# # Rank offset for selected tokens in the MoE routing (NOSLOT) and the row selection of the overflow loop

A Trainium2 kernel in Tile, reviewed for correctness before it was run.

## The reference

~~~python
import math
import jax, jax.numpy as jnp
from jax import lax
import numpy as np
D_MODEL = 1024
BATCH = 1
SEQ = 256
DEPTH = 2
N_MIXERS = 2
N_CONV_LAYERS = (DEPTH + 1) // 2
N_ATTN_LAYERS = DEPTH // 2
CONV_CH = D_MODEL
CONV_WIDTH = 31
DA_HEADS = D_MODEL // 128
DA_HEAD_DIM = 64
DA_V_DIM = 2 * DA_HEAD_DIM
ROPE_DIM = DA_HEAD_DIM // 4
ROPE_THETA = 500000.0
Q_BLOCK = 128
N_GROUPS = 4
EXPERTS_PER_GROUP = 8
N_EXPERTS = N_GROUPS * EXPERTS_PER_GROUP
TOP_K_IN_GROUP = 2
D_EXPERT = D_MODEL // 4
PLE_DIM = 256
EPS = 1e-6
kernel_name = "hybrid_conformer_diffattn_hmoe"
def rms_norm(x, g):
    xf = x.astype(jnp.float32)
    y = xf * lax.rsqrt(jnp.mean(xf * xf, axis=-1, keepdims=True) + EPS)
    return (y * g.astype(jnp.float32)).astype(x.dtype)
def layer_norm(x, g, b):
    xf = x.astype(jnp.float32)
    mu = jnp.mean(xf, axis=-1, keepdims=True)
    var = jnp.mean(jnp.square(xf - mu), axis=-1, keepdims=True)
    y = (xf - mu) * lax.rsqrt(var + EPS)
    return (y * g.astype(jnp.float32) + b.astype(jnp.float32)).astype(x.dtype)
def conformer_conv(h, w_pw1, b_pw1, w_dw, b_dw, ln_g, ln_b, w_pw2, b_pw2):
    u = h @ w_pw1 + b_pw1
    a, g = jnp.split(u, 2, axis=-1)
    v = a * jax.nn.sigmoid(g)
    v = lax.conv_general_dilated(
        v, w_dw[:, None, :], window_strides=(1,),
        padding=[(CONV_WIDTH - 1, 0)],
        dimension_numbers=("NWC", "WIO", "NWC"),
        feature_group_count=CONV_CH) + b_dw
    v = jax.nn.silu(layer_norm(v, ln_g, ln_b))
    return v @ w_pw2 + b_pw2
def rope_tables(positions):
    inv_freq = ROPE_THETA ** (-jnp.arange(0, ROPE_DIM, 2, dtype=jnp.float32) / ROPE_DIM)
    ang = positions.astype(jnp.float32)[..., None] * inv_freq
    return jnp.cos(ang)[:, :, None, None, :], jnp.sin(ang)[:, :, None, None, :]
def partial_rope(x, cos, sin):
    half = ROPE_DIM // 2
    x1 = x[..., :half].astype(jnp.float32)
    x2 = x[..., half:ROPE_DIM].astype(jnp.float32)
    rot = jnp.concatenate([x1 * cos - x2 * sin, x2 * cos + x1 * sin], axis=-1)
    return jnp.concatenate([rot.astype(x.dtype), x[..., ROPE_DIM:]], axis=-1)
def diff_attention(h, cos, sin, w_qkv, lam_params, subln_g, w_o, lam_init):
    B, S, _ = h.shape
    qkv = h @ w_qkv
    nq = DA_HEADS * 2 * DA_HEAD_DIM
    q = qkv[..., :nq].reshape(B, S, DA_HEADS, 2, DA_HEAD_DIM)
    k = qkv[..., nq:2 * nq].reshape(B, S, DA_HEADS, 2, DA_HEAD_DIM)
    v = qkv[..., 2 * nq:].reshape(B, S, DA_HEADS, DA_V_DIM)
    q = partial_rope(q, cos, sin)
    k = partial_rope(k, cos, sin)
    lp = lam_params.astype(jnp.float32)
    lam = jnp.exp(jnp.sum(lp[0] * lp[1])) - jnp.exp(jnp.sum(lp[2] * lp[3])) + lam_init
    scale = DA_HEAD_DIM ** -0.5
    neg = jnp.finfo(jnp.float32).min
    outs = []
    for blk in range(S // Q_BLOCK):
        q0 = blk * Q_BLOCK
        kend = q0 + Q_BLOCK
        qb = q[:, q0:kend]
        kb = k[:, :kend]
        vb = v[:, :kend]
        s = jnp.einsum("bqhcd,bkhcd->bhcqk", qb, kb).astype(jnp.float32) * scale
        mask = (q0 + jnp.arange(Q_BLOCK))[:, None] >= jnp.arange(kend)[None, :]
        a = jax.nn.softmax(jnp.where(mask, s, neg), axis=-1)
        wgt = (a[:, :, 0] - lam * a[:, :, 1]).astype(vb.dtype)
        outs.append(jnp.einsum("bhqk,bkhd->bqhd", wgt, vb))
    o = jnp.concatenate(outs, axis=1)
    o = rms_norm(o, subln_g) * (1.0 - lam_init)
    return o.reshape(B, S, DA_HEADS * DA_V_DIM) @ w_o
def hier_moe(h, w_rg, b_rg, w_re, b_re, w_gate, w_up, w_down):
    gl = (h @ w_rg).astype(jnp.float32) + b_rg
    g_idx = jnp.argmax(gl, axis=-1)
    g_oh = jax.nn.one_hot(g_idx, N_GROUPS, dtype=jnp.float32)
    g_w = jnp.sum(jax.nn.softmax(gl, axis=-1) * g_oh, axis=-1, keepdims=True)
    el = jnp.einsum("bsd,gde->bsge", h, w_re).astype(jnp.float32) + b_re
    el_sel = jnp.einsum("bsge,bsg->bse", el, g_oh)
    top_v, top_i = lax.top_k(el_sel, TOP_K_IN_GROUP)
    top_w = jax.nn.softmax(top_v, axis=-1) * g_w
    e_oh = jax.nn.one_hot(top_i, EXPERTS_PER_GROUP, dtype=jnp.float32)
    within = jnp.sum(e_oh * top_w[..., None], axis=-2)
    combine = (g_oh[..., :, None] * within[..., None, :]).astype(h.dtype)
    out = jnp.zeros_like(h)
    for g in range(N_GROUPS):
        hg = jnp.einsum("bsd,edf->bsef", h, w_gate[g])
        ug = jnp.einsum("bsd,edf->bsef", h, w_up[g])
        act = jax.nn.silu(hg) * ug * combine[:, :, g, :, None]
        out = out + jnp.einsum("bsef,efd->bsd", act, w_down[g])
    return out
def setup_inputs(seed: int = 0) -> dict:
    key = jax.random.key(seed)
    ks = iter(jax.random.split(key, 40))
    nrm = lambda shape, scale: jax.random.normal(next(ks), shape, jnp.float32) * scale
    gain = lambda shape: 1.0 + nrm(shape, 0.02)
    D, C = D_MODEL, CONV_CH
    nc, na = N_CONV_LAYERS, N_ATTN_LAYERS
    nq = DA_HEADS * 2 * DA_HEAD_DIM
    G, E, F = N_GROUPS, EXPERTS_PER_GROUP, D_EXPERT
    x = jax.random.normal(next(ks), (BATCH, SEQ, D), jnp.float32)
    p = jax.random.normal(next(ks), (DEPTH, BATCH, SEQ, PLE_DIM), jnp.float32)
    offs = jax.random.randint(next(ks), (BATCH, 1), 0, 1024, dtype=jnp.int32)
    positions = offs + jnp.arange(SEQ, dtype=jnp.int32)[None, :]
    return {
        "x": x, "p": p, "positions": positions,
        "norm_mix": gain((DEPTH, D)), "norm_ffn": gain((DEPTH, D)),
        "conv_w_pw1": nrm((nc, D, 2 * C), D ** -0.5), "conv_b_pw1": nrm((nc, 2 * C), 0.01),
        "conv_w_dw": nrm((nc, CONV_WIDTH, C), CONV_WIDTH ** -0.5), "conv_b_dw": nrm((nc, C), 0.01),
        "conv_ln_g": gain((nc, C)), "conv_ln_b": nrm((nc, C), 0.01),
        "conv_w_pw2": nrm((nc, C, D), C ** -0.5), "conv_b_pw2": nrm((nc, D), 0.01),
        "da_w_qkv": nrm((na, D, 2 * nq + DA_HEADS * DA_V_DIM), D ** -0.5),
        "da_lambda": nrm((na, 4, DA_HEAD_DIM), 0.1),
        "da_subln": gain((na, DA_V_DIM)),
        "da_w_o": nrm((na, DA_HEADS * DA_V_DIM, D), (DA_HEADS * DA_V_DIM) ** -0.5),
        "moe_w_rg": nrm((DEPTH, D, G), D ** -0.5), "moe_b_rg": nrm((DEPTH, G), 0.01),
        "moe_w_re": nrm((DEPTH, G, D, E), D ** -0.5), "moe_b_re": nrm((DEPTH, G, E), 0.01),
        "moe_w_gate": nrm((DEPTH, G, E, D, F), D ** -0.5),
        "moe_w_up": nrm((DEPTH, G, E, D, F), D ** -0.5),
        "moe_w_down": nrm((DEPTH, G, E, F, D), F ** -0.5),
        "ple_norm": gain((DEPTH, D)),
        "ple_w_gate": nrm((DEPTH, D, D), D ** -0.5),
        "ple_w_proj": nrm((DEPTH, PLE_DIM, D), PLE_DIM ** -0.5),
        "final_norm": gain((D,)),
    }
def reference(x, p, positions, norm_mix, norm_ffn,
              conv_w_pw1, conv_b_pw1, conv_w_dw, conv_b_dw, conv_ln_g, conv_ln_b,
              conv_w_pw2, conv_b_pw2,
              da_w_qkv, da_lambda, da_subln, da_w_o,
              moe_w_rg, moe_b_rg, moe_w_re, moe_b_re, moe_w_gate, moe_w_up, moe_w_down,
              ple_norm, ple_w_gate, ple_w_proj, final_norm):
    cos, sin = rope_tables(positions)
    for i in range(DEPTH):
        j = i // N_MIXERS
        h = rms_norm(x, norm_mix[i])
        if i % N_MIXERS == 0:
            y = conformer_conv(h, conv_w_pw1[j], conv_b_pw1[j], conv_w_dw[j], conv_b_dw[j],
                               conv_ln_g[j], conv_ln_b[j], conv_w_pw2[j], conv_b_pw2[j])
        else:
            lam_init = 0.8 - 0.6 * math.exp(-0.3 * i)
            y = diff_attention(h, cos, sin, da_w_qkv[j], da_lambda[j], da_subln[j],
                               da_w_o[j], lam_init)
        x = x + y
        h = rms_norm(x, norm_ffn[i])
        x = x + hier_moe(h, moe_w_rg[i], moe_b_rg[i], moe_w_re[i], moe_b_re[i],
                         moe_w_gate[i], moe_w_up[i], moe_w_down[i])
        gate = jax.nn.sigmoid(rms_norm(x, ple_norm[i]) @ ple_w_gate[i])
        x = x + gate * (p[i] @ ple_w_proj[i])
    return rms_norm(x, final_norm)
_drawn_inputs = setup_inputs
def setup_inputs(seed=0):
    import zlib
    import numpy as np
    out = dict(_drawn_inputs(seed))
    spreads = {}
    factors = {'conv_b_pw1': 3.712,
     'conv_ln_b': 3.168,
     'da_subln': 9.274,
     'moe_b_rg': 6.031,
     'ple_norm': 22.809,
     'final_norm': 9.678}
    for name, (base, spread) in spreads.items():
        noise = np.random.default_rng([zlib.crc32(name.encode()), seed]).standard_normal(out[name].shape)
        drawn = base * np.exp(spread * noise) if base else spread * noise
        out[name] = __import__('jax').numpy.asarray(drawn.astype(out[name].dtype))
    for name, factor in factors.items():
        out[name] = (out[name] * factor).astype(out[name].dtype)
    return out
~~~

## The kernel before

This version gave wrong values:

~~~text
output 0 (1, 256, 1024): relative error 3.277e-01 (under 2e-2 is asked for); farthest at (0, 217, 863): 25.302989959716797 for 7.8023505210876465
~~~

Parts that the change does not touch are left out, as marked.

~~~python
import math
from contextlib import ExitStack
import numpy as np
import concourse.bass as bass
import concourse.tile as tile
from concourse import mybir
from concourse._compat import with_exitstack
F32 = mybir.dt.float32
F32R = mybir.dt.float32r
BF16 = mybir.dt.bfloat16
I32 = mybir.dt.int32
AF = mybir.ActivationFunctionType
ALU = mybir.AluOpType
AX = mybir.AxisListType
P = 128
T = 256
D = 1024
NC8 = 8
NE = 32
NG = 4
EPG = 8
F = 256
CAP = 64
GBUF = 5
NBUF = 4
POOL_TAPS = 11
OBLK = 128
TAPS = 31
NH = 8
HD = 64
EPS = 1e-6
NOSLOT = 512.0
BIG = 3.0e38
def dram(t, offset, ap):
    return bass.AP(tensor=t.tensor, offset=t.offset + offset, ap=ap)
@with_exitstack
def kernel_body(
    ctx: ExitStack, tc: tile.TileContext,
    x_in, p_in, positions, norm_mix, norm_ffn,
    conv_w_pw1, conv_b_pw1, conv_w_dw, conv_b_dw, conv_ln_g, conv_ln_b, conv_w_pw2, conv_b_pw2,
    da_w_qkv, da_lambda, da_subln, da_w_o,
    moe_w_rg, moe_b_rg, moe_w_re, moe_b_re, moe_w_gate, moe_w_up, moe_w_down,
    ple_norm, ple_w_gate, ple_w_proj, final_norm, out, dbg=None,
):
    nc = tc.nc
    dbg = dbg or {}
    ctx.enter_context(tc.manual_schedule())
    const = ctx.enter_context(tc.tile_pool(name="const", bufs=1))
    ring = ctx.enter_context(tc.tile_pool(name="ring", bufs=1))
    small = ctx.enter_context(tc.tile_pool(name="small", bufs=1))
    psum = ctx.enter_context(tc.tile_pool(name="psum", bufs=1, space=bass.MemoryType.PSUM))
    def ps_a(name="psa"):
        return psum.tile([P, 512], F32, tag="a", name=name, bufs=2)
    def ps_b(name="psb"):
        return psum.tile([P, 512], F32, tag="b", name=name, bufs=2)
    def ps_d(name="psd"):
        return psum.tile([P, 2, 512], F32, tag="d", name=name, bufs=2)
    def slot():
        return ring.tile([P, 4096], F32, tag="g", name="gslot", bufs=GBUF)
    def load_pw1(jj):
        v = slot().rearrange("p (s c n) -> p s c n", s=2, c=8)
        for s in range(2):
            nc.sync.dma_start(v[:, s], dram(conv_w_pw1, s * D + jj * 256,
                                            [[8 * 2 * D, P], [2 * D, 8], [1, 256]]))
        return v
    def load_rows(w, off):
        ts = []
        for s in range(2):
            v = slot().rearrange("p (c n) -> p c n", c=4)
            for k in range(2):
                nc.sync.dma_start(v[:, 2 * k:2 * k + 2],
                                  dram(w, off + (s * 4 + k * 2) * P * D, [[D, P], [P * D, 2], [1, D]]))
            ts.append(v)
        return ts
    def load_expert(i, e):
        gu = slot().rearrange("p (s c n) -> p s c n", s=2, c=8)
        dn = ring.tile([P, 2, D], F32, tag="n", name="nslot", bufs=NBUF)
        b = (i * NE + e) * D * F
        for s, w in ((0, moe_w_gate), (1, moe_w_up)):
            nc.sync.dma_start(gu[:, s], dram(w, b, [[8 * F, P], [F, 8], [1, F]]))
        nc.sync.dma_start(dn, dram(moe_w_down, b, [[2 * D, P], [D, 2], [1, D]]))
        return gu, dn
    def load_qkv(cols):
        v = slot().rearrange("p (c n) -> p c n", c=8)
        n0 = 0
        for c0, n in cols:
            nc.sync.dma_start(v[:, :, n0:n0 + n], dram(da_w_qkv, c0, [[3 * D, P], [P * 3 * D, 8], [1, n]]))
            n0 += n
        return v
    def load_qk(s):
        return load_qkv(((s * 256, 256), (D + s * 256, 256)))
    def load_v(n):
        return load_qkv(((2 * D + n * 512, 512),))
    def load_proj(i):
        wp = ring.tile([P, 2, D], F32, tag="n", name="wproj", bufs=NBUF)
        nc.sync.dma_start(wp, dram(ple_w_proj, i * 256 * D, [[2 * D, P], [D, 2], [1, D]]))
        return wp
    x = const.tile([P, 2, D], F32, name="x")
    for tt in range(2):
        nc.sync.dma_start(x[:, tt], dram(x_in, tt * P * D, [[D, P], [1, D]]))
    pw1 = [load_pw1(0), load_pw1(1)]
    gains = const.tile([P, 3, 8], F32, name="gains")
    for n, (g, i) in enumerate(((norm_mix, 0), (norm_ffn, 0), (norm_ffn, 1))):
        nc.scalar.dma_start(gains[:, n], dram(g, i * D, [[8, P], [1, 8]]))
    vrow = const.tile([65, P], F32, name="vrow")
    nc.scalar.dma_start(vrow[0:16], dram(conv_b_pw1, 0, [[P, 16], [1, P]]))
    nc.scalar.dma_start(vrow[16:24], dram(conv_b_dw, 0, [[P, 8], [1, P]]))
    nc.scalar.dma_start(vrow[24:32], dram(conv_ln_g, 0, [[P, 8], [1, P]]))
    nc.scalar.dma_start(vrow[32:40], dram(conv_ln_b, 0, [[P, 8], [1, P]]))
    for n, (g, i) in enumerate(((ple_norm, 0), (norm_mix, 1), (ple_norm, 1))):
        nc.scalar.dma_start(vrow[40 + 8 * n:48 + 8 * n], dram(g, i * D, [[P, 8], [1, P]]))
    nc.scalar.dma_start(vrow[64:65], dram(da_subln, 0, [[P, 1], [1, P]]))
    iot = const.tile([P, P], F32, name="iot")
    nc.gpsimd.iota(iot, pattern=[[1, P]], base=0, channel_multiplier=-1,
                   allow_small_or_imprecise_dtypes=True)
    mhalf = const.tile([P, 2], F32, name="mhalf")
    nc.gpsimd.memset(mhalf, -0.5)
    ident = const.tile([P, P], F32, name="ident")
    nc.vector.tensor_scalar(ident, iot, 0.0, None, op0=ALU.is_equal)
    before = const.tile([P, P], BF16, name="before")
    nc.vector.tensor_scalar(before, iot, 0.0, None, op0=ALU.is_gt)
    off_bf = const.tile([P, P], BF16, name="off_bf")
    nc.vector.tensor_scalar(off_bf, ident, -NOSLOT, None, op0=ALU.mult)
    before_off = const.tile([P, P], BF16, name="before_off")
    nc.vector.tensor_add(before_off, before, off_bf)
    ones_bf = const.tile([P, P], BF16, name="ones_bf")
    nc.vector.memset(ones_bf, 1.0)
    ones_row = const.tile([1, P], F32, name="ones_row")
    nc.vector.memset(ones_row, 1.0)
    ones_col = const.tile([P, 1], F32, name="ones_col")
    nc.vector.memset(ones_col, 1.0)
    mean_mat = const.tile([P, P], F32, name="mean_mat")
    nc.vector.memset(mean_mat, 1.0 / D)
    slot_row = const.tile([P, CAP], F32, name="slot_row")
    slot_col = const.tile([P, 1], F32, name="slot_col")
    group_row = const.tile([P, NE], F32, name="group_row")
    iota_x = const.tile([P, NE], F32, name="iota_x")
    spread = const.tile([NE, NE // 2, P], BF16, name="spread")
    def late_constants(pool):
        nc.gpsimd.iota(slot_row, pattern=[[1, CAP]], base=-int(NOSLOT), channel_multiplier=0,
                       allow_small_or_imprecise_dtypes=True)
        for h in range(2):
            nc.gpsimd.iota(slot_col[h * CAP:(h + 1) * CAP], pattern=[[0, 1]], base=-int(NOSLOT),
                           channel_multiplier=1, allow_small_or_imprecise_dtypes=True)
        nc.gpsimd.iota(group_row, pattern=[[1, NG], [0, EPG]], base=0, channel_multiplier=0,
                       allow_small_or_imprecise_dtypes=True)
        nc.gpsimd.iota(iota_x, pattern=[[1, NE]], base=0, channel_multiplier=0,
                       allow_small_or_imprecise_dtypes=True)
        spread_i = pool.tile([NE, NE * CAP], F32, name="spread_i")
        nc.gpsimd.iota(spread_i, pattern=[[1, NE], [0, CAP]], base=0, channel_multiplier=-1,
                       allow_small_or_imprecise_dtypes=True)
        nc.gpsimd.tensor_scalar(spread.rearrange("p a b -> p (a b)"), spread_i, 0.0, None, op0=ALU.is_equal)
    vT = const.tile([P, 65], F32, name="vT")
# ... lines 154 to 156 left out
    def rstd_of(ss, n, scale, name):
        r = small.tile([P, n], F32, tag="rstd" + name, name="rstd", bufs=2)
        nc.gpsimd.tensor_scalar(r, ss, scale, EPS, op0=ALU.mult, op1=ALU.add)
        nc.gpsimd.tensor_tensor(r, r, mhalf[:, 0:n], op=ALU.pow)
        return r
    def token_rstd(pool, tt):
        sq = pool.tile([P, D], F32, tag="sq", name="sq", bufs=1)
        ss = small.tile([P, 1], F32, tag="ss", name="ss", bufs=2)
# ... lines 165 to 179 left out
    with tc.tile_pool(name="conv", bufs=1) as cp:
        b2row = cp.tile([1, D], F32, name="b2row")
        nc.scalar.dma_start(b2row, dram(conv_b_pw2, 0, [[D, 1], [1, D]]))
        wdw = cp.tile([TAPS, D], F32, name="wdw")
        nc.scalar.dma_start(wdw, dram(conv_w_dw, 0, [[D, TAPS], [1, D]]))
        wT = cp.tile([P, 8, TAPS + 1], F32, name="wT")
# ... lines 186 to 192 left out
        vp = cp.tile([P, 8, T + TAPS - 1], F32, name="vp")
        nc.gpsimd.memset(vp[:, :, 0:TAPS - 1], 0.0)
        hT = cp.tile([P, 8, T], F32, name="hT")
        xn = cp.tile([P, 2, 8, P], F32, name="xn")
# ... lines 197 to 203 left out
        acc = cp.tile([P, 8, T], F32, name="acc")
        NV = TAPS - POOL_TAPS
        pend = {}
        def glu(j, pa, pg):
            sg = cp.tile([P, T], F32, tag="sg", name="sg", bufs=2)
            nc.scalar.activation(sg, pg, AF.Sigmoid, bias=vT[:, 8 + j:9 + j])
            nc.vector.scalar_tensor_tensor(vp[:, j, TAPS - 1:], pa, vT[:, j:j + 1], sg,
                                           op0=ALU.add, op1=ALU.mult)
        def pool_taps(j):
            part = cp.tile([P, T], F32, tag="part", name="part", bufs=2)
            prev = None
            for k in range(NV, TAPS):
                pr = cp.tile([P, T], F32, tag="prod", name="prod", bufs=4)
                nc.scalar.activation(pr, vp[:, j, k:k + T], AF.Copy, scale=wT[:, j, k:k + 1])
                if prev is not None:
                    nc.gpsimd.tensor_tensor(part, prev, pr, op=ALU.add)
                    prev = part
                else:
                    prev = pr
            return part
        def vector_taps(j):
            pc = ps_b("chain").rearrange("p (s t) -> p s t", s=2)
            nc.vector.tensor_scalar(pc[:, 0], vp[:, j, 0:T], wT[:, j, 0:1], vT[:, 16 + j:17 + j],
                                    op0=ALU.mult, op1=ALU.add)
            nc.vector.tensor_scalar(pc[:, 1], vp[:, j, 1:1 + T], wT[:, j, 1:2], None, op0=ALU.mult)
            for k in range(2, NV):
                nc.vector.scalar_tensor_tensor(pc[:, k % 2], vp[:, j, k:k + T], wT[:, j, k:k + 1], pc[:, k % 2],
                                               op0=ALU.mult, op1=ALU.add)
            return pc
        def join(j):
            part, pc = pend.pop(j)
            nc.vector.tensor_tensor(part, pc[:, 0], part, op=ALU.add)
            nc.vector.tensor_tensor(acc[:, j], pc[:, 1], part, op=ALU.add)
        for jj in range(4):
            if jj + 2 < 4:
# ... lines 239 to 258 left out
        sq = cp.tile([P, 8, T], F32, name="sqc")
        for j in range(8):
            nc.vector.tensor_tensor(acc[:, j], acc[:, j], pmean[:, 0, 0:T], op=ALU.subtract)
            nc.scalar.activation(sq[:, j], acc[:, j], AF.Square)
        pv = ps_d("pvar")
# ... lines 264 to 267 left out
        var = small.tile([P, 2], F32, name="var")
# ... lines 269 to 290 left out
    def moe(i, between):
        with tc.tile_pool(name=f"moe{i}", bufs=1) as mp:
            xh = mp.tile([P, 2, 8, P], F32R, name="xh")
            xl = mp.tile([P, 2, 8, P], F32R, name="xl")
            wgt_hl = mp.tile([P, 2, NE, 2], F32R, name="wgt_hl")
            sr = mp.tile([P, 2, NE], F32, name="sr")
            srT = mp.tile([NE, T], BF16, name="srT")
            wgt = mp.tile([P, 2, NE], F32, name="wgt")
            cnt = mp.tile([P, NE], F32, name="cnt")
            with tc.tile_pool(name=f"route{i}", bufs=1) as rp:
                rg = rp.tile([P, 8, NG], F32, name="rg")
                nc.scalar.dma_start(rg, dram(moe_w_rg, i * D * NG, [[8 * NG, P], [NG, 8], [1, NG]]))
                re = rp.tile([P, NG, 8, EPG], F32, name="re")
                nc.scalar.dma_start(re, dram(moe_w_re, i * NG * D * EPG,
                                             [[8 * EPG, P], [D * EPG, NG], [1, 8 * EPG]]))
                brow = rp.tile([P, NG + NE], F32, name="brow")
                nc.scalar.dma_start(brow[:, 0:NG], dram(moe_b_rg, i * NG, [[0, P], [1, NG]]))
                nc.scalar.dma_start(brow[:, NG:], dram(moe_b_re, i * NE, [[0, P], [1, NE]]))
                hT = rp.tile([P, 8, T], F32, name="hT")
                logit = rp.tile([P, 2, NE + 8], F32, name="logit")
# ... lines 311 to 324 left out
                def small_tiles(shape, dt, name):
                    return [rp.tile(shape, dt, name=f"{name}{tt}") for tt in both]
# ... lines 327 to 333 left out
                selb = rp.tile([P, 2, NE], BF16, name="selb")
                for tt in both:
                    nc.vector.scalar_tensor_tensor(logit[:, tt, NE:NE + NG], lg[:, tt, NE:], rs[tt], brow[:, 0:NG],
                                                   op0=ALU.mult, op1=ALU.add)
                    nc.vector.scalar_tensor_tensor(logit[:, tt, 0:NE], lg[:, tt, 0:NE], rs[tt], brow[:, NG:],
                                                   op0=ALU.mult, op1=ALU.add)
                for tt in both:
                    nc.vector.max(g8[tt], logit[:, tt, NE:])
# ... lines 342 to 371 left out
                for tt in both:
                    xv = x[:, tt].rearrange("t (q c) -> t c q", c=8)
                    nc.scalar.activation(xh[:, tt], xv, AF.Copy, scale=rs[tt])
                    nc.vector.scalar_tensor_tensor(xl[:, tt], xv, rs[tt], xh[:, tt].bitcast(F32), op0=ALU.mult,
                                                   op1=ALU.subtract)
                ng = small_tiles([P, 1], F32, "ng")
                gz = small_tiles([P, 1], F32, "gz")
# ... lines 379 to 387 left out
                for tt in both:
                    nc.vector.scalar_tensor_tensor(w1[tt], e2[tt], 1.0, gz[tt], op0=ALU.add, op1=ALU.mult)
                for tt in both:
                    nc.vector.reciprocal(w1[tt], w1[tt])
# ... lines 392 to 395 left out
                for tt in both:
                    nc.vector.scalar_tensor_tensor(wgt[:, tt], oh1[tt], w1[tt], oh2[tt], op0=ALU.mult, op1=ALU.add)
                nc.vector.tensor_copy(wgt_hl[:, :, :, 0], wgt)
                nc.vector.tensor_tensor(wgt_hl[:, :, :, 1], wgt, wgt_hl[:, :, :, 0].bitcast(F32),
                                        op=ALU.subtract)
                nc.vector.tensor_copy(cnt, pcn[:, 0:NE])
            g_ffn = gains[:, 1 + i]
            with tc.tile_pool(name=f"exp{i}", bufs=1) as ep:
                Ss, hgs, wcols, gus, acts, acTs, dns, sts, wts = {}, {}, {}, {}, {}, {}, {}, {}, {}
                def spots(q):
                    S = ep.tile([P, 2, 4, CAP], F32R, tag="S", name="S", bufs=2)
# ... lines 407 to 411 left out
                def dispatch(q, half):
                    S = Ss[q]
                    if half == 0:
                        for u in range(2):
                            hgs[2 * q + u] = ep.tile([P, 8, 2 * CAP], F32, tag="hg", name="hg", bufs=3)
# ... lines 417 to 433 left out
                def slots(u):
                    S = Ss[u // 2]
# ... lines 436 to 442 left out
                    wc = ep.tile([P, 1], F32, tag="wc", name="wc", bufs=3)
                    for h in range(2):
                        nc.vector.tensor_reduce(wc[h * 64:(h + 1) * 64],
                                                pw[h * 64:(h + 1) * 64, 256 + 2 * h:258 + 2 * h],
                                                axis=AX.X, op=ALU.add)
                    wcols[u] = wc
                    st = ep.tile([P, T], F32R, tag="st", name="st", bufs=4)
# ... lines 450 to 460 left out
                def finish_up(u):
                    ps = gus.pop(u)
                    sg = ep.tile([P, F], F32, tag="sg", name="sg", bufs=2)
                    nc.scalar.activation(sg, ps[:, 0:F], AF.Silu)
                    a = ep.tile([P, F], F32, tag="a", name="a", bufs=2)
                    nc.vector.scalar_tensor_tensor(a, sg, wcols.pop(u), ps[:, F:2 * F], op0=ALU.mult, op1=ALU.mult)
                    acts[u] = a
                def turn(u):
# ... lines 469 to 473 left out
                    aT = ep.tile([P, 2, P], F32, tag="aT", name="aT", bufs=2)
                    nc.scalar.activation(aT.rearrange("p c s -> p (c s)"), pt[:, 0:256], AF.Copy)
                    acTs[u] = aT
                def down(u):
                    aT = acTs.pop(u)
                    pd = ps_d()
                    dh = ep.tile([P, 2, 512], F32R, tag="dh", name="dh", bufs=1)
                    dl = ep.tile([P, 2, 512], F32R, tag="dl", name="dl", bufs=1)
                    for k in range(2):
                        for c in range(2):
                            for h in range(2):
                                nc.tensor.matmul(pd[h * 64:(h + 1) * 64, k],
                                                 aT[:, c, h * 64:(h + 1) * 64],
                                                 wts[2 * u + h][1][:, c, k * 512:(k + 1) * 512],
                                                 start=(c == 0), stop=(c == 1))
                        nc.scalar.activation(dh[:, k], pd[:, k], AF.Copy)
                        nc.vector.tensor_tensor(dl[:, k], pd[:, k], dh[:, k].bitcast(F32), op=ALU.subtract)
                    dns[u] = (dh, dl)
                def combine(u):
                    dh, dl = dns.pop(u)
                    st = sts.pop(u)
                    for tt in range(2):
                        ps = ps_d()
                        for xx, k in ((dh, 0), (dh, 1), (dl, 0), (dl, 1)):
                            nc.tensor.matmul(ps[:, k], st[:, tt * P:(tt + 1) * P], xx[:, k], start=(xx is dh),
                                             stop=(xx is dl))
                        nc.vector.tensor_add(x[:, tt], x[:, tt], ps.rearrange("p k n -> p (k n)"))
                NP = NE // 2
                spots(0)
                dispatch(0, 0)
                dispatch(0, 1)
                for u in range(NP + 1):
                    if u < NP:
                        for e in (2 * u, 2 * u + 1):
                            wts[e] = load_expert(i, e)
                        q = u // 2 + 1
                        gate_up(u)
                        slots(u)
                        finish_up(u)
                        if q < NP // 2:
                            if u % 2 == 0:
                                spots(q)
                            dispatch(q, u % 2)
                        turn(u)
                    if u:
                        combine(u - 1)
                    if u < NP:
                        down(u)
                    between(u, ep)
            with tc.tile_pool(name=f"over{i}", bufs=1) as op:
                nb = op.tile([P, NE], F32, name="nb")
                nb2 = op.tile([P, NE], F32, name="nb2")
                nc.vector.tensor_scalar(nb, cnt, float(CAP), None, op0=ALU.is_gt)
                nc.vector.tensor_scalar(nb2, cnt, float(CAP + OBLK), None, op0=ALU.is_gt)
                nc.vector.tensor_add(nb, nb, nb2)
                iota_o = op.tile([P, OBLK], F32, name="iota_o")
                nc.gpsimd.iota(iota_o, pattern=[[1, OBLK]], base=0, channel_multiplier=0,
                               allow_small_or_imprecise_dtypes=True)
                one = op.tile([P, NE], F32, name="one")
                nc.vector.memset(one, 1.0)
                cum = op.tile([P, NE], F32, name="cum")
                nc.vector.tensor_tensor_scan(cum, one, nb, 0.0, op0=ALU.mult, op1=ALU.add)
                exc = op.tile([P, NE], F32, name="exc")
                nc.vector.tensor_sub(exc, cum, nb)
                n_i = op.tile([1, 1], I32, name="n_i")
                nc.vector.tensor_copy(n_i, cum[0:1, NE - 1:NE])
                it = op.tile([P, 1], F32, name="it")
                nc.vector.memset(it, 0.0)
                n_reg = nc.values_load(n_i[0:1, 0:1], min_val=0, max_val=7)
                with tc.For_i(0, n_reg, 1):
                    lo = op.tile([P, NE], F32, name="lo")
                    hi = op.tile([P, NE], F32, name="hi")
                    mk = op.tile([P, NE], F32, name="mk")
                    nc.vector.tensor_scalar(lo, exc, it, None, op0=ALU.is_le)
                    nc.vector.tensor_scalar(hi, cum, it, None, op0=ALU.is_gt)
                    nc.vector.tensor_mul(mk, lo, hi)
                    ev = op.tile([P, 1], F32, name="ev")
                    scr = op.tile([P, NE], F32, name="scr")
                    nc.vector.scalar_tensor_tensor(scr, mk, 1.0, iota_x, op0=ALU.mult, op1=ALU.mult,
                                                   accum_out=ev)
                    st0 = op.tile([P, 1], F32, name="st0")
                    scr2 = op.tile([P, NE], F32, name="scr2")
                    nc.vector.scalar_tensor_tensor(scr2, mk, 1.0, exc, op0=ALU.mult, op1=ALU.mult,
                                                   accum_out=st0)
                    base = op.tile([P, 1], F32, name="base")
                    nc.vector.tensor_sub(base, it, st0)
                    nc.vector.tensor_scalar(base, base, float(OBLK), float(CAP) - NOSLOT, op0=ALU.mult, op1=ALU.add)
                    nc.vector.tensor_scalar(it, it, 1.0, None, op0=ALU.add)
                    e_i = op.tile([1, 1], I32, name="e_i")
                    nc.vector.tensor_copy(e_i, ev[0:1])
                    e_reg = nc.sync.value_load(e_i[0:1, 0:1], min_val=0, max_val=NE - 1)
                    S = op.tile([P, 2, OBLK], F32, name="So")
                    STo = op.tile([P, T], F32, name="STo")
                    wv = op.tile([P, 2], F32, name="wv")
                    pst = ps_b()
                    for tt in range(2):
                        s1 = op.tile([P, NE], F32, name="s1")
                        rk = op.tile([P, 1], F32, name="rk")
                        nc.vector.scalar_tensor_tensor(s1, mk, 1.0, sr[:, tt], op0=ALU.mult, op1=ALU.mult,
                                                       accum_out=rk)
                        nc.vector.tensor_sub(rk, rk, base)
                        nc.vector.tensor_scalar(S[:, tt], iota_o, rk, None, op0=ALU.is_equal)
                        s2 = op.tile([P, NE], F32, name="s2")
                        nc.vector.scalar_tensor_tensor(s2, mk, 1.0, wgt[:, tt], op0=ALU.mult, op1=ALU.mult,
                                                       accum_out=wv[:, tt:tt + 1])
                        nc.tensor.transpose(pst[:, tt * P:(tt + 1) * P], S[:, tt], ident)
                    nc.scalar.activation(STo, pst[:, 0:T], AF.Copy)
                    pwc = ps_b()
                    for tt in range(2):
                        nc.tensor.matmul(pwc[:, 0:1], S[:, tt], wv[:, tt:tt + 1], start=(tt == 0),
                                         stop=(tt == 1))
                    wco = op.tile([P, 1], F32, name="wco")
                    nc.vector.tensor_copy(wco, pwc[:, 0:1])
                    hgo = op.tile([P, 8, OBLK], F32, name="hgo")
                    for c4 in range(2):
                        ps = ps_a()
                        for c in range(4):
                            n = 0
                            for tt in range(2):
                                for xx in (xh, xl):
                                    nc.tensor.matmul(ps[:, c * OBLK:(c + 1) * OBLK],
                                                     xx[:, tt, c4 * 4 + c].bitcast(F32), S[:, tt],
                                                     start=(n == 0), stop=(n == 3))
                                    n += 1
                        g = g_ffn[:, c4 * 4:c4 * 4 + 4]
                        nc.vector.tensor_tensor(hgo[:, c4 * 4:c4 * 4 + 4],
                                                ps.rearrange("p (c t) -> p c t", c=4),
                                                g[:, :, None].to_broadcast([P, 4, OBLK]), op=ALU.mult)
                    wg_e = moe_w_gate.rearrange("l g e d f -> (l g e) d f")
                    wu_e = moe_w_up.rearrange("l g e d f -> (l g e) d f")
                    wd_e = moe_w_down.rearrange("l g e f d -> (l g e) f d")
                    pgu = ps_a()
                    for c in range(8):
                        wc = op.tile([P, 2, F], F32, tag="wco_s", name="wcs", bufs=3)
                        for s, w in ((0, wg_e), (1, wu_e)):
                            nc.sync.dma_start(
                                wc[:, s], w[bass.ds(e_reg + i * NE, 1)].rearrange(
                                    "o (p c) f -> p (o c) f", c=8)[:, c])
                        nc.tensor.matmul(pgu, hgo[:, c], wc.rearrange("p s f -> p (s f)"), start=(c == 0),
                                         stop=(c == 7))
                    sg = op.tile([P, F], F32, name="sgo")
                    nc.scalar.activation(sg, pgu[:, 0:F], AF.Silu)
                    ao = op.tile([P, F], F32, name="ao")
                    nc.vector.scalar_tensor_tensor(ao, sg, wco, pgu[:, F:], op0=ALU.mult, op1=ALU.mult)
                    pt = ps_b()
                    for c in range(2):
                        nc.tensor.transpose(pt[:, c * P:(c + 1) * P], ao[:, c * P:(c + 1) * P], ident)
                    aT = op.tile([P, 2, P], F32, name="aTo")
                    nc.scalar.activation(aT.rearrange("p c s -> p (c s)"), pt[:, 0:256], AF.Copy)
                    for k in range(2):
                        ks = slice(k * 512, (k + 1) * 512)
                        wd = op.tile([P, 2, 512], F32, tag="wd_s", name="wds", bufs=2)
                        for c in range(2):
                            nc.sync.dma_start(
                                wd[:, c], wd_e[bass.ds(e_reg + i * NE, 1)].rearrange(
                                    "o (c p) n -> p (o c) n", c=2)[:, c, ks])
                        po = ps_a()
                        for c in range(2):
                            nc.tensor.matmul(po, aT[:, c], wd[:, c], start=(c == 0), stop=(c == 1))
                        do = op.tile([P, 512], F32, tag="do", name="do", bufs=2)
                        nc.scalar.activation(do, po, AF.Copy)
                        for tt in range(2):
                            py = ps_a()
                            nc.tensor.matmul(py, STo[:, tt * P:(tt + 1) * P], do, start=True, stop=True)
                            nc.vector.tensor_add(x[:, tt, ks], x[:, tt, ks], py)
        dump(f"x_moe{i}", x)
    def ple_proj(i, pp, pool):
        wp = load_proj(i)
        pT = pool.tile([P, 2, T], F32, name="pT")
        for tt in range(2):
            pi = pool.tile([P, 256], F32, tag="pin", name="pin", bufs=2)
            nc.scalar.dma_start(pi, dram(p_in, (i * T + tt * P) * 256, [[256, P], [1, 256]]))
            pt = ps_b()
            pv = pi.rearrange("t (q c) -> t c q", c=2)
            for c in range(2):
                nc.tensor.transpose(pt[:, c * P:(c + 1) * P], pv[:, c], ident)
            nc.scalar.activation(pT[:, :, tt * P:(tt + 1) * P],
                                 pt[:, 0:256].rearrange("p (c t) -> p c t", c=2), AF.Copy)
        yield
        for tt in range(2):
            for k in range(2):
                ps = ps_a()
                for c in range(2):
                    nc.tensor.matmul(ps, pT[:, c, tt * P:(tt + 1) * P], wp[:, c, k * 512:(k + 1) * 512],
                                     start=(c == 0), stop=(c == 1))
                nc.scalar.activation(pp[:, tt, k * 512:(k + 1) * 512], ps, AF.Copy)
                yield
    def ple(i, pp, wts, lp, after):
        hT = lp.tile([P, 8, T], F32, tag="oT", name="hT")
        g = vT[:, 40 + 16 * i:48 + 16 * i]
        for tt in range(2):
            transpose_rows(x[:, tt].rearrange("t (c p) -> t c p", c=8), hT, g, tt)
        rs = [token_rstd(lp, tt) for tt in range(2)]
        for tt in range(2):
            for k in range(2):
# ... lines 669 to 673 left out
                sg = lp.tile([P, 512], F32, tag="qkT", name="sg", bufs=4)
# ... lines 675 to 679 left out
    def attention(ap, hT, rope, lam, mask, qkw, vw, wo):
        lam_init = 0.8 - 0.6 * math.exp(-0.3)
        scale = HD ** -0.5
        oT = ap.tile([P, NH, T], F32, tag="oT", name="oT")
        v = ap.tile([P, 2, D], F32, name="v")
# ... lines 685 to 695 left out
        def qk_proj(s):
            qk = ap.tile([P, 2, 512], F32, tag="qk", name="qk", bufs=2)
            qks[s] = qk
            for tt in range(2):
# ... lines 700 to 709 left out
                r = [ap.tile([P, 8, 8], F32, tag=f"r{n}", name=f"r{n}", bufs=2) for n in range(4)]
# ... lines 711 to 714 left out
        def heads(s):
            qk = qks.pop(s)
            for hh in range(2):
# ... lines 718 to 722 left out
                qkT = ap.tile([P, 2, T], F32, tag="qkT", name="qkT", bufs=4)
# ... lines 724 to 726 left out
        def scores(n):
            s, hh, qb = units[n]
            qkT = qkTs[2 * s + hh]
            K = (qb + 1) * P
            psc = ps_d()
            mx = small.tile([P, 2], F32, tag="mx", name="mx", bufs=2)
            z = small.tile([P, 2], F32, tag="z", name="z", bufs=2)
            sc = ap.tile([P, 2, T], F32, tag="sc", name="sc", bufs=2)
# ... lines 735 to 738 left out
            for cc in range(2):
                nc.vector.tensor_tensor_reduce(sc[:, cc, 0:K], psc[:, cc, 0:K], mask[:, T - K:],
                                               1.0, -BIG, op0=ALU.add, op1=ALU.max,
                                               accum_out=mx[:, cc:cc + 1])
            nc.vector.tensor_scalar(mx, mx, -scale, None, op0=ALU.mult)
            e = ap.tile([P, 2, T], F32, tag="e", name="e", bufs=2)
# ... lines 745 to 750 left out
            w = ap.tile([P, T], F32, tag="w", name="w", bufs=2)
            nc.vector.scalar_tensor_tensor(w[:, 0:K], e[:, 0, 0:K], z[:, 0:1], e[:, 1, 0:K],
                                           op0=ALU.mult, op1=ALU.subtract)
            us[n] = w
        def turn_weights(n):
            s, hh, qb = units[n]
            w = us.pop(n)
            K = (qb + 1) * P
# ... lines 759 to 761 left out
            wT = ap.tile([P, T], F32, tag="wT", name="wT", bufs=2)
            nc.scalar.activation(wT[:, 0:K], pw[:, 0:K], AF.Copy)
            us[n] = wT
        def values(n):
# ... lines 766 to 771 left out
            osq = ap.tile([P, P], F32, tag="osq", name="osq", bufs=2)
            oss = small.tile([P, 1], F32, tag="oss", name="oss", bufs=2)
            nc.scalar.activation(osq, po[:, 0:P], AF.Square, accum_out=oss)
            o = ap.tile([P, P], F32, tag="o", name="o", bufs=2)
# ... lines 776 to 838 left out
    def rope_tables(pool):
        posi = pool.tile([P, 2], I32, name="posi")
        for tt in range(2):
            nc.gpsimd.dma_start(posi[:, tt:tt + 1], dram(positions, tt * P, [[1, P], [1, 1]]))
        pos = pool.tile([P, 2], F32, name="pos")
        nc.vector.tensor_copy(pos, posi)
        inv = (np.float32(500000.0) ** (-np.arange(0, 16, 2, dtype=np.float32) / np.float32(16))).astype(np.float32)
        ang = pool.tile([P, 2, 8], F32, name="ang")
# ... lines 847 to 854 left out
        for shift, name in ((0.25, "cos"), (0.0, "sin")):
            k = pool.tile([P, 2, 8], F32, name="k" + name)
            nc.vector.tensor_scalar(k, ang, 1.0 / two_pi, shift, op0=ALU.mult, op1=ALU.add)
            nc.vector.tensor_scalar(k, k, magic, magic, op0=ALU.add, op1=ALU.subtract)
            r = pool.tile([P, 2, 8], F32, name="r" + name)
            nc.vector.scalar_tensor_tensor(r, k, -c1, ang, op0=ALU.mult, op1=ALU.add)
            nc.vector.scalar_tensor_tensor(r, k, -c2, r, op0=ALU.mult, op1=ALU.add)
            nc.vector.scalar_tensor_tensor(r, k, -c3, r, op0=ALU.mult, op1=ALU.add)
            nc.vector.tensor_scalar(r, r, math.pi / 2 if shift else 0.0, 3.1415925, op0=ALU.add, op1=ALU.min)
            nc.vector.tensor_scalar(r, r, -3.1415925, None, op0=ALU.max)
            t = pool.tile([P, 2, 8], F32, name=name)
# ... lines 866 to 868 left out
    def lam_col(pool):
        lp = pool.tile([P, 2, 2, HD], F32, name="lp")
        nc.gpsimd.dma_start(lp.rearrange("p a b d -> p (a b d)"), dram(da_lambda, 0, [[0, P], [1, 4 * HD]]))
        pr = pool.tile([P, 2, HD], F32, name="lpr")
        nc.vector.tensor_tensor(pr, lp[:, :, 0], lp[:, :, 1], op=ALU.mult)
        sm = pool.tile([P, 2], F32, name="lsm")
        nc.vector.tensor_reduce(sm, pr, axis=AX.X, op=ALU.add)
        nc.scalar.activation(sm, sm, AF.Exp)
        lam = pool.tile([P, 1], F32, name="lam")
        nc.vector.scalar_tensor_tensor(lam, sm[:, 0:1], 0.8 - 0.6 * math.exp(-0.3), sm[:, 1:2], op0=ALU.add,
                                       op1=ALU.subtract)
        return lam
    side = ctx.enter_context(tc.tile_pool(name="side", bufs=1))
    pp = side.tile([P, 2, D], F32, name="pp")
# ... lines 883 to 897 left out
    mask = side.tile([P, T], F32, name="mask")
    nc.gpsimd.memset(mask, 0.0)
    nc.gpsimd.affine_select(out=mask[:, P:], in_=mask[:, P:], pattern=[[-1, P]], compare_op=ALU.is_ge,
                            fill=-1.0e30, base=0, channel_multiplier=1)
    with tc.tile_pool(name="attn", bufs=1) as ap:
        hTa = ap.tile([P, 8, T], F32, name="hTa")
# ... lines 904 to 924 left out
    with tc.tile_pool(name="ple", bufs=1) as lp:
        ple(1, pp, plw1, lp, lambda tt, k: None)
    with tc.tile_pool(name="fin", bufs=1) as fp:
        gf = fp.tile([P, D], F32, name="gf")
        nc.scalar.dma_start(gf, dram(final_norm, 0, [[0, P], [1, D]]))
        for tt in range(2):
            sq = fp.tile([P, D], F32, tag="sq", name="sq", bufs=2)
            ss = small.tile([P, 1], F32, tag="ss", name="ss", bufs=2)
            nc.scalar.activation(sq, x[:, tt], AF.Square, accum_out=ss)
            r = rstd_of(ss, 1, 1.0 / D, "n")
            y = fp.tile([P, D], F32, tag="y", name="y", bufs=2)
            nc.vector.scalar_tensor_tensor(y, x[:, tt], r, gf, op0=ALU.mult, op1=ALU.mult)
            nc.sync.dma_start(dram(out, tt * P * D, [[D, P], [1, D]]), y)
_INS = ["x", "p", "positions", "norm_mix", "norm_ffn", "conv_w_pw1", "conv_b_pw1", "conv_w_dw", "conv_b_dw",
# ... lines 939 to 941 left out
_OUTS = [((1, 256, 1024), "float32")]
def kernel(**inputs):
# ... lines 944 to 948 left out
    for name in _INS:
        a = np.ascontiguousarray(inputs[name])
        arrays[f"in_{name}_dram"] = a
        args.append(nc.dram_tensor(f"in_{name}_dram", a.shape, mybir.dt.from_np(a.dtype), kind="ExternalInput").ap())
    for i, (shape, dtype) in enumerate(_OUTS):
        args.append(nc.dram_tensor(f"out_{i}_dram", shape, mybir.dt.from_np(np.dtype(dtype)),
# ... lines 955 to 960 left out
~~~

## The change

Each token's rank inside an expert is stored as `rank - NOSLOT` when the token is selected and as a plain count otherwise, so that one comparison with a shifted iota finds the slot. The offset goes from 512 to 256, so that every such value is an integer of magnitude at most 256 and survives the bf16 copy `srT` that is broadcast over the slots. In the overflow loop the smaller offset would let unselected tokens fall into the second block's window. A term `far` therefore pushes every non-negative rank out of reach.

~~~diff
--- before.py
+++ after.py
@@ -28,9 +28,9 @@
 TAPS = 31
 NH = 8
 HD = 64
 EPS = 1e-6
-NOSLOT = 512.0
+NOSLOT = 256.0
 BIG = 3.0e38
 def dram(t, offset, ap):
     return bass.AP(tensor=t.tensor, offset=t.offset + offset, ap=ap)
 @with_exitstack
@@ -570,9 +570,11 @@
                         s1 = op.tile([P, NE], F32, name="s1")
                         rk = op.tile([P, 1], F32, name="rk")
                         nc.vector.scalar_tensor_tensor(s1, mk, 1.0, sr[:, tt], op0=ALU.mult, op1=ALU.mult,
                                                        accum_out=rk)
-                        nc.vector.tensor_sub(rk, rk, base)
+                        far = op.tile([P, 1], F32, name="far")
+                        nc.vector.tensor_scalar(far, rk, 0.0, 1024.0, op0=ALU.is_ge, op1=ALU.mult)
+                        nc.vector.scalar_tensor_tensor(rk, rk, base, far, op0=ALU.subtract, op1=ALU.add)
                         nc.vector.tensor_scalar(S[:, tt], iota_o, rk, None, op0=ALU.is_equal)
                         s2 = op.tile([P, NE], F32, name="s2")
                         nc.vector.scalar_tensor_tensor(s2, mk, 1.0, wgt[:, tt], op0=ALU.mult, op1=ALU.mult,
                                                        accum_out=wv[:, tt:tt + 1])
~~~

## The check

The check is the build for the chip, then a run in the instruction-level simulator with its race detector on. The run must end, and the outputs must be finite and agree with the reference within bounds. The ways it can end:

A. it passes
B. a data race: two accesses to the same memory (SBUF, PSUM or DRAM) that nothing orders, a PSUM bank conflict among them
C. a semaphore race: a wait that different increments can meet, or an increment or clear that is not ordered with a wait and can change what the wait sees
D. deadlock or hang: instructions wait on each other for ever, whether the build finds the cycle, the simulator stops, or the run times out
E. NaN or inf turns up in an output or on the way
F. wrong values: finite, but they differ from the reference by more than the check allows
G. a read of memory that was never written or still holds another tile's data, or an access out of bounds
H. the build refuses the kernel: no space, an operand or instruction that the hardware rules do not allow, or a check of the builder such as low-precision accumulation
I. the chip stops the program with an error

## The review, before the run

**What the old value did.** `srT` is `mp.tile([NE, T], BF16)`. With 512, a selected token held -512..-257, where bf16 steps by 2. Rank 1 is -511, a tie that rounds to -512, which is slot 0. Rank 3 is -509 and rounds to -508, which is slot 4.
- `sr` is F32, so the dispatch matrix `S` was right while the return matrix `st` was wrong for odd ranks.
- About half of the token-expert pairs then got another token's output, or none.
- `ple_norm` (22.8) and `da_subln` (9.3) amplify such an error, so 0.33 overall is plausible from this cause alone.

**New value, main path.** `before_off` is `before` (0/1) plus -256 on the diagonal, exact in bf16.
- Selected: `rank - 256`, rank 0..255, so -256..-1. Unselected: a count of 0..255. All are exact in bf16.
- `slot_row` and `slot_col` use `base=-int(NOSLOT)`, so they hold -256..-193. Ranks 0..63 match exactly once. Ranks of 64 and up are at least -192, and unselected tokens are at least 0, so neither matches.
- `spread` has a single 1 per column, so the broadcast matmul adds nothing to the value.

**Overflow loop.** `base = (it - st0)*128 + 64 - 256`, which is -192 for block 0 and -64 for block 1.
- Selected: `far` is 0 because rk is at most -1. The result is `rank - 64` or `rank - 192`, as wanted.
- Unselected with count c: block 0 gives c + 192, already beyond `iota_o` (0..127). Block 1 gives c + 64, which would match for c < 64. With `far` it is at least 1088.
- The edge c = 0 is covered by `is_ge`; a sum of -0.0 also compares as at least 0.
- The operand order `(rk - base) + far` matches `op0=ALU.subtract, op1=ALU.add`.
- Two blocks reach rank 319, and no count exceeds 256. The 512 assignments allow at most seven blocks, within `max_val=7`.

**Ordering and slots.** `far` is written and read by consecutive VectorE instructions on a tracked tile. Its single slot is reused in the second `tt` trip only after that read, as with `rk` and `s1`. The in-place `rk` update has identical input and output patterns. No semaphore is written by hand.

**PSUM.** The change touches no PSUM tile. In `down`, the `h` halves use different quadrants of a bank. In `combine`, the two `k` chains use different banks, so `start` in one does not clear the other.

**Space.** `far` adds a few bytes per partition to pool `over`, opened after `exp` closes. The visible `exp` tiles need about 34 KiB and the `over` tiles less, so the peak does not move.

**Operands.** All inputs of the new instructions are F32 `[P, 1]` SBUF tiles from partition 0. A `tensor_scalar` with a comparison and two immediates is an ordinary VectorE form. VectorE computes in fp32, exact for these small integers.

**Layouts.** Dispatch uses d = 8q + c in `xv`, in the gate/up loads and in `gains`. The overflow loads use the same split, and their down projection uses f = c*128 + p on both sides.

**Least trust.** The computation of `sr` and `srT` and the bodies of `spots` and `slots` are left out. A literal 512 tied to the offset there, or a second independent numeric fault, would still give wrong values. The visible uses all go through `NOSLOT`, and the bf16 rounding accounts for the earlier error.

Chances: A 84%, B 2%, C 1%, D 1%, E 1%, F 8%, G 1%, H 1%, I 1%.

Forecast: A.

## The result

The version passed the check.

## Why

The version passed. The visible code points to one cause for the earlier error, and to the change of `NOSLOT` as the cure.

**The bf16 copy of the ranks.** `srT = mp.tile([NE, T], BF16)` holds one value per expert and token, and a selected token's value is its rank minus `NOSLOT`.
- With 512 these values lay in -512..-257, where bf16 holds only even integers. Rank 1 (-511) became -512, which is slot 0. Rank 3 (-509) became -508, which is slot 4. Rank 63 (-449) became -448, outside the 64 slots.
- `sr` is F32, so a forward selection read from `sr` kept the true rank and disagreed with a return path read from `srT`.
- With 256 every value has magnitude at most 256, and bf16 holds all those integers exactly.

**Why 256 and not less.** Ranks run from 0 to 255, so selected values are -256..-1 and unselected counts are 0 or more. With 128, ranks of 128 and up would be non-negative, and `far` would throw them out of an overflow block.

**The shifted iotas.** `slot_row` and `slot_col` start at `base=-int(NOSLOT)`, and the overflow base uses `float(CAP) - NOSLOT`. All three move together. A literal 512 left in one of the two iotas would have matched no token at all there. Left in the overflow base, it would have matched no token in a first block and ranks 0..63, already served, in a second.

**The overflow rows.**
- `base` is -192 for an expert's first block and -64 for its second. A selected rank r becomes r - 64 or r - 192.
- `far` is taken from `rk` before the in-place subtraction. Computed after it, `is_ge` would be true for the very rows inside the window, and 1024 would remove them.
- An unselected count c in the second block would be c + 64 without `far`. Selected ranks fill only columns 0..63 there, and an unselected token should carry weight 0 in `wgt`. So leaving `far` out would probably have added nothing to the output; not run.

**Ordering.** `far` has one slot, written and read on VectorE in each of the two `tt` trips, with dependencies tracked as for `rk` and `s1`. The edit adds no PSUM access, DMA or hand-written wait.

**What the runs decide.** The version before gave relative error 3.277e-01, and the one after passed. Neither half of the edit was run alone. By calculation `far` alone could not have helped: with 512, unselected rows already fell at c + 448 or c + 320, beyond the 128 columns.

The evidence does not settle whether the overflow loop ran at all, since its count depends on the data. A second block needs an expert with more than 192 of the 256 tokens. How far inside the bounds the result lies is not shown, and the lines that fill and read `srT` are left out.

## On a chip

No run on a chip is shown. In the overflow loop the shifted `rk` is a `[P, 1]` value used as a scalar operand by the next VectorE instruction, and `far` is a `[P, 1]` tensor operand of the instruction after its own; "VectorE: DVE Perf Modes" in the Trainium skill says such a value can be read stale when no semaphore separates the two. A chip run therefore rests on the waits that are generated from the tracked tiles, which are not printed.

## The review in hindsight

The forecast was right. The step that decided it was "With 512, a selected token held -512..-257, where bf16 steps by 2", followed by the rounding of ranks 1 and 3. That explained the earlier error from a tile's dtype, and the same arithmetic showed that 256 is exact.

The review then checked both iotas, both overflow blocks and the edge c = 0, and it named the bodies that were left out as the place of least trust.

One point stops short. "Block 1 gives c + 64, which would match for c < 64" is true, but those columns, 64..127, hold no selected token. With weight 0 for unselected tokens they would probably add nothing. The review did not say what a match would cost, so `far` looks more necessary than the visible code shows.

## What to carry to other kernels

When integers used for equality tests pass through a bf16 tile, work out their range after every offset: bf16 holds every integer up to magnitude 256 but not every one beyond, and a larger sentinel can quietly merge neighbours. When a sentinel changes, recompute every window that depends on it, and check that valid and invalid values remain disjoint in each. A test that separates the two kinds by sign belongs before the shift that moves valid values into the window.
